# Low half of the normalised activations computed wholly on the Vector engine, with one progress semaphore; GpSimd kept to weight splitting

A Trainium2 kernel in raw Bass, reviewed for correctness before it was run.

## The reference

~~~python
import math
import jax, jax.numpy as jnp
from jax import lax
import numpy as np
D_MODEL = 1024
BATCH = 1
SEQ = 128
DEPTH = 2
DEC_BATCH = 1
DEC_SEQ = 512
PAST_LEN = 128
GRID_W = 64
N_ATT_LAYERS = (DEPTH + 1) // 2
N_SSD_LAYERS = DEPTH // 2
EPS = 1e-6
MIX_W = D_MODEL
DA_HEADS = 4
DA_HD = 64
DA_QK_W = DA_HEADS * 2 * DA_HD
DA_V_W = DA_HEADS * 2 * DA_HD
POOL_W = MIX_W - DA_V_W
POOL_WINDOWS = (2, 4, 8, 16)
POOL_GROUPS = 4
POOL_GC = POOL_W // POOL_GROUPS
ATT_IN_W = 2 * DA_QK_W + DA_V_W + POOL_W
Q_BLOCK = 128
ROPE_THETA = 10000.0
ROPE_NF = DA_HD // 4
SSD_DI = 2 * D_MODEL
SSD_HEADDIM = 64
SSD_HEADS = SSD_DI // SSD_HEADDIM
SSD_GROUPS = 4
SSD_STATE = 128
SSD_CONV = 3
SSD_CHUNK = 128
SSD_XBC_W = SSD_DI + 2 * SSD_GROUPS * SSD_STATE
SSD_IN_W = SSD_DI + SSD_XBC_W + 2 * SSD_HEADS
D_FF = 2816
FFN_CONV = 3
kernel_name = "hybrid_diffusion_diffattn_pool_ssd_step"
def rmsnorm(x, g):
    xf = x.astype(jnp.float32)
    y = xf * lax.rsqrt(jnp.mean(xf * xf, axis=-1, keepdims=True) + EPS)
    return (y * g.astype(jnp.float32)).astype(x.dtype)
def adaln(cvec, w, b):
    m = jax.nn.silu(cvec) @ w + b
    return jnp.split(m, 6, axis=-1)
def modulate(x, g, shift, scale):
    return rmsnorm(x, g) * (1 + scale[..., None, :]) + shift[..., None, :]
def dwconv_centered(x, w, b):
    k = w.shape[0]
    y = lax.conv_general_dilated(x, w[:, None, :].astype(x.dtype), window_strides=(1,),
                                 padding=[(k // 2, k - 1 - k // 2)],
                                 dimension_numbers=('NWC', 'WIO', 'NWC'),
                                 feature_group_count=x.shape[-1])
    return y + b
def axial_rope_tables(n_lat):
    rows = n_lat // GRID_W
    r, col = jnp.meshgrid(jnp.arange(rows, dtype=jnp.float32), jnp.arange(GRID_W, dtype=jnp.float32), indexing='ij')
    inv = ROPE_THETA ** (-jnp.arange(ROPE_NF, dtype=jnp.float32) / ROPE_NF)
    ang = jnp.stack([r.reshape(-1)[:, None] * inv, col.reshape(-1)[:, None] * inv], axis=1)
    return jnp.cos(ang), jnp.sin(ang)
def apply_axial_rope(x, cos, sin):
    shp = x.shape
    xr = x.astype(jnp.float32).reshape(shp[:-1] + (2, 2, ROPE_NF))
    x1, x2 = xr[..., 0, :], xr[..., 1, :]
    c = cos[None, :, None, None]
    s = sin[None, :, None, None]
    out = jnp.stack([x1 * c - x2 * s, x1 * s + x2 * c], axis=-2)
    return out.reshape(shp).astype(x.dtype)
def diff_attention(q, k, v, lam):
    b, lq = q.shape[:2]
    nb = lq // Q_BLOCK
    qb = jnp.moveaxis(q.reshape(b, nb, Q_BLOCK, DA_HEADS, 2, DA_HD), 1, 0)
    scale = DA_HD ** -0.5
    def block(qi):
        s = jnp.einsum('bqhcd,bkhcd->bhcqk', qi, k).astype(jnp.float32) * scale
        p = jax.nn.softmax(s, axis=-1)
        a = p[:, :, 0] - lam * p[:, :, 1]
        return jnp.einsum('bhqk,bkhe->bqhe', a.astype(v.dtype), v)
    o = lax.map(block, qb)
    return jnp.moveaxis(o, 0, 1).reshape(b, lq, DA_HEADS, 2 * DA_HD)
def multiscale_pool(x, w, scale):
    b, n, _ = x.shape
    xg = x.reshape(b, n, POOL_GROUPS, POOL_GC)
    cs = jnp.pad(jnp.cumsum(xg.astype(jnp.float32), axis=1), ((0, 0), (1, 0), (0, 0), (0, 0)))
    t = jnp.arange(n)
    pooled = []
    for gi, win in enumerate(POOL_WINDOWS):
        lo = jnp.clip(t - win // 2, 0, n)
        hi = jnp.clip(t + win // 2, 0, n)
        cg = cs[:, :, gi]
        mean = (cg[:, hi] - cg[:, lo]) / (hi - lo).astype(jnp.float32)[:, None]
        pooled.append(mean - xg[:, :, gi].astype(jnp.float32))
    pg = jnp.stack(pooled, axis=2).astype(x.dtype)
    y = jnp.einsum('bngc,gcd->bngd', pg, w)
    return y.reshape(b, n, POOL_W) * scale
def even_mixer(h, w_in, lam_vecs, subln_g, pool_w, pool_scale, w_out, lam_init, rope=None, ctx_k=None, ctx_v=None):
    b, n = h.shape[:2]
    proj = h @ w_in
    q, k, v, xpool = jnp.split(proj, [DA_QK_W, 2 * DA_QK_W, 2 * DA_QK_W + DA_V_W], axis=-1)
    q = q.reshape(b, n, DA_HEADS, 2, DA_HD)
    k = k.reshape(b, n, DA_HEADS, 2, DA_HD)
    v = v.reshape(b, n, DA_HEADS, 2 * DA_HD)
    if rope is None:
        q_att, k_all, v_all = q, k, v
    else:
        q_att = apply_axial_rope(q, *rope)
        k_all = jnp.concatenate([apply_axial_rope(k, *rope), ctx_k.astype(k.dtype)], axis=1)
        v_all = jnp.concatenate([v, ctx_v.astype(v.dtype)], axis=1)
    lv = lam_vecs.astype(jnp.float32)
    lam = jnp.exp(jnp.sum(lv[0] * lv[1])) - jnp.exp(jnp.sum(lv[2] * lv[3])) + lam_init
    o = diff_attention(q_att, k_all, v_all, lam)
    o = rmsnorm(o, subln_g) * (1 - lam_init)
    pool_out = multiscale_pool(xpool, pool_w, pool_scale)
    out = jnp.concatenate([o.reshape(b, n, DA_V_W), pool_out], axis=-1) @ w_out
    return out, k, v
def ssd_chunked(x, dt, a, bm, cm, init_state):
    b, n = x.shape[:2]
    nc = n // SSD_CHUNK
    r = SSD_HEADS // SSD_GROUPS
    xc = x.astype(jnp.float32).reshape(b, nc, SSD_CHUNK, SSD_GROUPS, r, SSD_HEADDIM)
    dtc = dt.reshape(b, nc, SSD_CHUNK, SSD_GROUPS, r)
    bc = bm.astype(jnp.float32).reshape(b, nc, SSD_CHUNK, SSD_GROUPS, SSD_STATE)
    cc = cm.astype(jnp.float32).reshape(b, nc, SSD_CHUNK, SSD_GROUPS, SSD_STATE)
    acs = jnp.cumsum(dtc * a.reshape(SSD_GROUPS, r), axis=2)
    seg = acs[:, :, :, None] - acs[:, :, None, :]
    lower = jnp.tril(jnp.ones((SSD_CHUNK, SSD_CHUNK), dtype=bool))[:, :, None, None]
    lmat = jnp.exp(jnp.where(lower, seg, -jnp.inf))
    cb = jnp.einsum('bcign,bcjgn->bcijg', cc, bc)
    wmat = cb[..., None] * lmat * dtc[:, :, None]
    y_diag = jnp.einsum('bcijgr,bcjgrp->bcigrp', wmat, xc)
    xw = (jnp.exp(acs[:, :, -1:] - acs) * dtc)[..., None] * xc
    chunk_states = jnp.einsum('bcjgn,bcjgrp->bcgrpn', bc, xw)
    chunk_decay = jnp.exp(acs[:, :, -1])
    def step(state, inp):
        cs_, dec = inp
        return state * dec[..., None, None] + cs_, state
    s0 = init_state.astype(jnp.float32).reshape(b, SSD_GROUPS, r, SSD_HEADDIM, SSD_STATE)
    final, starts = lax.scan(step, s0, (jnp.moveaxis(chunk_states, 1, 0), jnp.moveaxis(chunk_decay, 1, 0)))
    starts = jnp.moveaxis(starts, 0, 1)
    y_off = jnp.einsum('bcign,bcgrpn->bcigrp', cc, starts) * jnp.exp(acs)[..., None]
    y = (y_diag + y_off).reshape(b, n, SSD_HEADS, SSD_HEADDIM)
    return y, final.reshape(b, SSD_HEADS, SSD_HEADDIM, SSD_STATE)
def ssd_mixer(h, w_in, conv_w, conv_b, dt_bias, a_log, d_skip, norm_g, w_out, init_f=None, init_b=None):
    b, n = h.shape[:2]
    proj = h @ w_in
    z, xbc, dt = jnp.split(proj, [SSD_DI, SSD_DI + SSD_XBC_W], axis=-1)
    xbc = jax.nn.silu(dwconv_centered(xbc, conv_w, conv_b))
    xs, bm, cm = jnp.split(xbc, [SSD_DI, SSD_DI + SSD_GROUPS * SSD_STATE], axis=-1)
    xs = xs.reshape(b, n, SSD_HEADS, SSD_HEADDIM)
    bm = bm.reshape(b, n, SSD_GROUPS, SSD_STATE)
    cm = cm.reshape(b, n, SSD_GROUPS, SSD_STATE)
    dt = jax.nn.softplus(dt.astype(jnp.float32).reshape(b, n, 2, SSD_HEADS) + dt_bias.astype(jnp.float32))
    a = -jnp.exp(a_log.astype(jnp.float32))
    if init_f is None:
        init_f = jnp.zeros((b, SSD_HEADS, SSD_HEADDIM, SSD_STATE), jnp.float32)
        init_b = jnp.zeros((b, SSD_HEADS, SSD_HEADDIM, SSD_STATE), jnp.float32)
    y_f, s_f = ssd_chunked(xs, dt[:, :, 0], a[0], bm, cm, init_f)
    y_b, s_b = ssd_chunked(jnp.flip(xs, 1), jnp.flip(dt[:, :, 1], 1), a[1], jnp.flip(bm, 1), jnp.flip(cm, 1), init_b)
    y = y_f + jnp.flip(y_b, 1) + xs.astype(jnp.float32) * d_skip.astype(jnp.float32)[:, None]
    y = y.reshape(b, n, SSD_DI) * jax.nn.silu(z.astype(jnp.float32))
    y = rmsnorm(y, norm_g).astype(h.dtype)
    return y @ w_out, s_f, s_b
def conv_ffn(h, w_up, conv_w, conv_b, w_down):
    u = dwconv_centered(h @ w_up, conv_w, conv_b)
    g, v = jnp.split(u, 2, axis=-1)
    return (jax.nn.silu(g) * v) @ w_down
def setup_inputs(seed: int = 0) -> dict:
    key = jax.random.key(seed)
    ks = iter(jax.random.split(key, 48))
    def nrm(shape, scale):
        return jax.random.normal(next(ks), shape, jnp.float32) * scale
    def gain(shape):
        return 1.0 + nrm(shape, 0.05)
    def dt_bias(shape):
        dt = jnp.exp(jax.random.uniform(next(ks), shape, jnp.float32, math.log(1e-3), math.log(1e-1)))
        return dt + jnp.log(-jnp.expm1(-dt))
    d = D_MODEL
    return {
        "x_prompt": nrm((BATCH, SEQ, d), 1.0),
        "x_sample": nrm((DEC_BATCH, DEC_SEQ, d), 1.0),
        "cache_k": nrm((DEC_BATCH, N_ATT_LAYERS, PAST_LEN, DA_HEADS, 2, DA_HD), 1.0),
        "cache_v": nrm((DEC_BATCH, N_ATT_LAYERS, PAST_LEN, DA_HEADS, 2 * DA_HD), 1.0),
        "state_ssm_fwd": nrm((DEC_BATCH, N_SSD_LAYERS, SSD_HEADS, SSD_HEADDIM, SSD_STATE), 0.1),
        "state_ssm_bwd": nrm((DEC_BATCH, N_SSD_LAYERS, SSD_HEADS, SSD_HEADDIM, SSD_STATE), 0.1),
        "c": nrm((DEC_BATCH, d), 1.0),
        "c_ctx": nrm((d,), 1.0),
        "ada_w": nrm((DEPTH, d, 6 * d), 0.5 * d ** -0.5),
        "ada_b": nrm((DEPTH, 6 * d), 0.02),
        "norm_mix_g": gain((DEPTH, d)),
        "norm_ffn_g": gain((DEPTH, d)),
        "att_w_in": nrm((N_ATT_LAYERS, d, ATT_IN_W), d ** -0.5),
        "att_lambda": nrm((N_ATT_LAYERS, 4, DA_HD), 0.1),
        "att_subln_g": gain((N_ATT_LAYERS, 2 * DA_HD)),
        "pool_w": nrm((N_ATT_LAYERS, POOL_GROUPS, POOL_GC, POOL_GC), POOL_GC ** -0.5),
        "pool_scale": gain((N_ATT_LAYERS, POOL_W)),
        "att_w_out": nrm((N_ATT_LAYERS, MIX_W, d), MIX_W ** -0.5),
        "ssd_w_in": nrm((N_SSD_LAYERS, d, SSD_IN_W), d ** -0.5),
        "ssd_conv_w": nrm((N_SSD_LAYERS, SSD_CONV, SSD_XBC_W), SSD_CONV ** -0.5),
        "ssd_conv_b": nrm((N_SSD_LAYERS, SSD_XBC_W), 0.02),
        "ssd_dt_bias": dt_bias((N_SSD_LAYERS, 2, SSD_HEADS)),
        "ssd_a_log": jnp.log(jax.random.uniform(next(ks), (N_SSD_LAYERS, 2, SSD_HEADS), jnp.float32, 1.0, 16.0)),
        "ssd_d": gain((N_SSD_LAYERS, SSD_HEADS)),
        "ssd_norm_g": gain((N_SSD_LAYERS, SSD_DI)),
        "ssd_w_out": nrm((N_SSD_LAYERS, SSD_DI, d), SSD_DI ** -0.5),
        "ffn_w_up": nrm((DEPTH, d, 2 * D_FF), d ** -0.5),
        "ffn_conv_w": nrm((DEPTH, FFN_CONV, 2 * D_FF), FFN_CONV ** -0.5),
        "ffn_conv_b": nrm((DEPTH, 2 * D_FF), 0.02),
        "ffn_w_down": nrm((DEPTH, D_FF, d), D_FF ** -0.5),
        "final_norm_g": gain((d,)),
    }
def reference(x_prompt, x_sample, cache_k, cache_v, state_ssm_fwd, state_ssm_bwd, c, c_ctx,
              ada_w, ada_b, norm_mix_g, norm_ffn_g,
              att_w_in, att_lambda, att_subln_g, pool_w, pool_scale, att_w_out,
              ssd_w_in, ssd_conv_w, ssd_conv_b, ssd_dt_bias, ssd_a_log, ssd_d, ssd_norm_g, ssd_w_out,
              ffn_w_up, ffn_conv_w, ffn_conv_b, ffn_w_down, final_norm_g):
    rope = axial_rope_tables(x_sample.shape[1])
    xp, xs = x_prompt, x_sample
    k_new, v_new, sf_new, sb_new = [], [], [], []
    for l in range(DEPTH):
        i = l // 2
        mod_p = adaln(c_ctx, ada_w[l], ada_b[l])
        mod_s = adaln(c, ada_w[l], ada_b[l])
        hp = modulate(xp, norm_mix_g[l], mod_p[0], mod_p[1])
        hs = modulate(xs, norm_mix_g[l], mod_s[0], mod_s[1])
        if l % 2 == 0:
            lam_init = 0.8 - 0.6 * math.exp(-0.3 * l)
            att = (att_w_in[i], att_lambda[i], att_subln_g[i], pool_w[i], pool_scale[i], att_w_out[i])
            mp, kp, vp = even_mixer(hp, *att, lam_init)
            ms = even_mixer(hs, *att, lam_init, rope=rope, ctx_k=cache_k[:, i], ctx_v=cache_v[:, i])[0]
            k_new.append(kp)
            v_new.append(vp)
        else:
            ssd = (ssd_w_in[i], ssd_conv_w[i], ssd_conv_b[i], ssd_dt_bias[i], ssd_a_log[i], ssd_d[i], ssd_norm_g[i], ssd_w_out[i])
            mp, sf, sb = ssd_mixer(hp, *ssd)
            ms = ssd_mixer(hs, *ssd, init_f=state_ssm_fwd[:, i], init_b=state_ssm_bwd[:, i])[0]
            sf_new.append(sf.astype(x_prompt.dtype))
            sb_new.append(sb.astype(x_prompt.dtype))
        xp = xp + mod_p[2][..., None, :] * mp
        xs = xs + mod_s[2][..., None, :] * ms
        ffn = (ffn_w_up[l], ffn_conv_w[l], ffn_conv_b[l], ffn_w_down[l])
        xp = xp + mod_p[5][..., None, :] * conv_ffn(modulate(xp, norm_ffn_g[l], mod_p[3], mod_p[4]), *ffn)
        xs = xs + mod_s[5][..., None, :] * conv_ffn(modulate(xs, norm_ffn_g[l], mod_s[3], mod_s[4]), *ffn)
    y_prompt = rmsnorm(xp, final_norm_g)
    y_sample = rmsnorm(xs, final_norm_g)
    new_cache_k = jnp.stack(k_new, axis=1)
    new_cache_v = jnp.stack(v_new, axis=1)
    new_state_fwd = jnp.stack(sf_new, axis=1)
    new_state_bwd = jnp.stack(sb_new, axis=1)
    return (y_prompt, y_sample, new_cache_k, new_cache_v, new_state_fwd, new_state_bwd)
_drawn_inputs = setup_inputs
def setup_inputs(seed=0):
    import zlib
    import numpy as np
    out = dict(_drawn_inputs(seed))
    spreads = {}
    factors = {'norm_ffn_g': 2.833,
     'att_lambda': 8.0,
     'att_subln_g': 3.959,
     'pool_scale': 3.889,
     'ssd_d': 8.0,
     'ssd_norm_g': 4.206,
     'ffn_conv_b': 6.999,
     'state_ssm_fwd': 4.248,
     'state_ssm_bwd': 4.895}
    for name, (base, spread) in spreads.items():
        noise = np.random.default_rng([zlib.crc32(name.encode()), seed]).standard_normal(out[name].shape)
        drawn = base * np.exp(spread * noise) if base else spread * noise
        out[name] = __import__('jax').numpy.asarray(drawn.astype(out[name].dtype))
    for name, factor in factors.items():
        out[name] = (out[name] * factor).astype(out[name].dtype)
    return out
~~~

## The kernel before

This version passed the check below.

Parts that the change does not touch are left out, as marked.

~~~python
import math
from contextlib import ExitStack
import numpy as np
import concourse.bass as bass
from concourse import mybir
F32 = mybir.dt.float32
F32R = mybir.dt.float32r
ALU = mybir.AluOpType
ACT = mybir.ActivationFunctionType
AXX = mybir.AxisListType.X
P = 128
D = 1024
KD = D // P
NP_, NS = 128, 512
W = NP_ + 1 + NS + 1
HALF = W // 4 * 2 + 2
HALVES = (slice(0, HALF), slice(HALF, W))
S0 = NP_ + 1
CHUNKS = 1 + NS // P
HEADS = 4
HD = 64
KEYS = NS + P
FF = 2816
FT = FF // P
PARTS = ((0, 8), (8, 8), (16, 6))
DI = 2048
GROUPS = 4
GH = 8
EPS = 1e-6
LAM_INIT = 0.8 - 0.6 * math.exp(0.0)
POOL_WINDOWS = (2, 4, 8, 16)
T_A, T_B, T_F0 = 0, 16, 24
FFN_TILES = 2 * FT + 3 * KD
T_E = T_F0 + FFN_TILES
T_O = T_E + 40
T_F1 = T_O + 16
T_END = T_F1 + FFN_TILES
A_B, A_E, A_O = T_B, T_E, T_O
A_F1 = A_O + 8
END = 229344
def chunk_col(c):
    return 0 if c == 0 else S0 + (c - 1) * P
PARAM_ROWS = (("c_ctx", 8), ("c", 8), ("norm_mix_g", 16), ("norm_ffn_g", 16), ("pool_scale", 4), ("att_subln_g", 1),
              ("ada_b", 96), ("ssd_norm_g", 16), ("ssd_conv_w", 72), ("ssd_conv_b", 24), ("ffn_conv_w", 264),
              ("ffn_conv_b", 88))
PARAM_AT = {}
# ... lines 47 to 50 left out
N_PARAM = _n
PARAM_TILES = -(-N_PARAM // P)
N_PAR_DMA = sum((PARAM_AT[n_] + r_ - 1) // P - PARAM_AT[n_] // P + 1 for n_, r_ in PARAM_ROWS)
# ... lines 54 to 79 left out
ATT = att_schedule()
OUT_FIRST = (0, 1, 2, 4, 5, 6, 3, 7)
ATT_READER = {"rotq": "dve", "rotk": "dve", "trk": "act", "trv": "act", "S": "act", "T": "act", "PV": "act",
# ... lines 83 to 93 left out
ATT_USE, ATT_END = uses_of(ATT, ATT_READER, lambda ev: [ev + (0,), ev + (1,)] if ev[0] == "S" else [ev])
# ... lines 95 to 135 left out
SSD = ssd_schedule()
SSD_READER = {"dtT": "dve", "sum": "dve", "acsT": "act", "trB": "act", "trx": "act", "init": "act", "csb": "dve", "csf": "dve", "cb": "dve", "yd": "dve",
              "yo": "dve", "yT": "dve", "stT": "act"}
SSD_USE, SSD_END = uses_of(
    SSD, SSD_READER,
    lambda ev: [ev + (0,), ev + (1,)] if ev[0] in ("sum", "acsT", "trB", "trx", "yo", "stT") else [ev])
G_AT = {ev: i + 1 for i, ev in enumerate(ev for ev in ATT if ev[0] in ("rbO", "pool"))}
# ... lines 143 to 146 left out
CS_LIST = [ev for ev in SSD if ev[0] in ("csb", "csf")]
CS_AT = {ev: i for i, ev in enumerate(CS_LIST)}
# ... lines 149 to 164 left out
def build(nc, A, O):
    with ExitStack() as ctx:
# ... lines 167 to 225 left out
        diag = a("diag", [P, CHUNKS, P])
        tn = [a(f"tn{i}", [P, W]) for i in range(2)]
        cg, cv, sg, hm = (a(n, [P, W]) for n in ("cg", "cv", "sg", "hm"))
        rbs = a("rbs", [P, W])
# ... lines 230 to 247 left out
        a = phase(x_at)
        rope = a("rope", [P, 2, NS])
        inv_n = a("inv_n", [P, NP_ + NS])
        qz = a("qz", [P, 2, NP_ + NS])
        kT = a("kT", [P, NP_ + KEYS])
        v_tok = [a(f"v_tok{i}", [P, CHUNKS + 1, P]) for i in range(2)]
        q_raw, k_raw, v_raw = (a(n, [P, W]) for n in ("q_raw", "k_raw", "v_raw"))
# ... lines 255 to 261 left out
        pmul = a("pmul", [P, W])
        rtmp = pmul[:, 0:NS]
        o_sb = a("o_sb", [P, W])
        o_sq = a("o_sq", [P, W])
# ... lines 266 to 275 left out
        R = a("R", [P, 2, GH, P])
# ... lines 277 to 294 left out
        scr_x = nc.dram_tensor("scr_x", (P, KD, W), F32, kind="Internal").ap()
        scr_acs = nc.dram_tensor("scr_acs", (CHUNKS, 64, P), F32, kind="Internal").ap()
        ps = ctx.enter_context(nc.psum_tensor("ps", [P, 8 * 512], F32))
# ... lines 298 to 302 left out
        def sem(name):
            return ctx.enter_context(nc.semaphore(name))
# ... lines 305 to 322 left out
        memset_done = sem("memset_done")
        xt_ps = sem("xt_ps")
        xt_done = sem("xt_done")
        wdt_hi_done = sem("wdt_hi_done")
        lam_e = sem("lam_e")
        abc_done = sem("abc_done")
        lam_s = sem("lam_s")
        ada_hi_done = sem("ada_hi_done")
        ada_split = sem("ada_split")
        ada_mm = sem("ada_mm")
        ada_rows = sem("ada_rows")
        ada_cols = sem("ada_cols")
        mod_done = sem("mod_done")
        sq_added = sem("sq_added")
        y_added = sem("y_added")
        sq_ready = sem("sq_ready")
        ss_done = sem("ss_done")
        ms_done = sem("ms_done")
        root_done = sem("root_done")
        diag_done = sem("diag_done")
        rb_done = sem("rb_done")
        t_done = sem("t_done")
        h_hi_done = sem("h_hi_done")
        h_ready = sem("h_ready")
        h_ready_odd = sem("h_ready_odd")
        shifted = sem("shifted")
        att_mm = sem("att_mm")
        att_free_act = sem("att_free_act")
        att_free_dve = sem("att_free_dve")
        q_roped = sem("q_roped")
        k_roped = sem("k_roped")
        smax = sem("smax")
        att_a = sem("att_a")
        o_sqd = sem("o_sqd")
        o_root = sem("o_root")
        o_dg = sem("o_dg")
        o_hi = sem("o_hi")
        pool_y = sem("pool_y")
        pool_hi = sem("pool_hi")
        g_ready = sem("mix_ready")
        ffn_id = sem("ffn_id")
        ffn_silu = sem("ffn_silu")
        hm_done = sem("hm_done")
        ffn_hi = sem("ffn_hi")
        f_ready = sem("ffn_ready")
        dtT_mm = sem("dtT_mm")
        dtT_copied = sem("dtT_copied")
        dt_xb = sem("dt_xb")
        dt_exp = sem("dt_exp")
        da_done = sem("da_done")
# ... lines 373 to 382 left out
        seg_exp = sem("seg_exp")
        W_done = sem("W_done")
        y_done = sem("y_done")
        yn_hi = sem("yn_hi")
        y_ready = sem("y_ready")
        y_sqd = sem("y_sqd")
        y_ss = sem("y_ss")
        yr_ms = sem("yr_ms")
        yr_root = sem("yr_root")
        yr_dg = sem("yr_dg")
        yr_rb = sem("yr_rb")
        fin_ps = sem("fin_ps")
        fin_y = sem("fin_y")
        so_x = sem("so_x")
        da_read = sem("da_read")
        pmat_in = sem("pmat_in")
        y_stored = [sem("y_stored0"), sem("y_stored1")]
        block = ctx.enter_context(nc.Block())
        def pcol(name, i=0):
            return par[:, PARAM_AT[name] + i:PARAM_AT[name] + i + 1]
        def modc(layer, j, k, s):
            i = layer * 48 + j * 8 + k
            return mod[:, i, s:s + 1]
        def h_done(n, k):
            return (h_ready, h_ready_odd)[k % 2], 4 * n + k // 2 + 1
        def sums(n):
            return sums0[:, :] if n == 0 else sums_[:, :]
        def acc_free(a_):
            ends = acc_ends[a_]
            return (acc_free_act if ends[0] == "act" else acc_free_dve), ends[1]
        acc_ends, count = [], {"act": 0, "dve": 0}
        for a_ in range(A_F1 + FFN_TILES):
            who = "dve"
            if a_ < 12 or (A_E <= a_ < A_O and (a_ - A_E) % 10 >= 6):
                who = "act"
            count[who] += 1
            acc_ends.append((who, count[who]))
        def dve_accs(a_):
            assert acc_ends[a_][0] == "dve"
            return acc_ends[a_][1]
        def y_squares(k):
            return y_sums[:, :] if k == 0 else (y_sq if k < 12 else y_sq_end)[k % 2][:, 0:W]
        def att_end(key):
            who, n = ATT_END[ATT_USE[key]]
            return (att_free_act if who == "act" else att_free_dve), n
        def ssd_end(key):
            who, n = SSD_END[SSD_USE[key]]
            return (ssd_free_act if who == "act" else ssd_free_dve), n
        def att_col(t):
# ... lines 432 to 447 left out
        ADA_F = 20
        ADA_B = ((8, 9), (10, 11), (12, 13), (14, 15), (16,), (17,), (18,), (19,))
        ADA_PAIRS = (8, 6, 0)
        def ada_bufs(s, half=None):
            j = s % 2 if half is None else half
            if half is None and s < 8:
                return ada0[s % 5], ada_hi[j], ada0_lo[s % 5], tn[j]
            return ada1[j], ada_hi[j], ada1_lo[j], ada_row[j]
        def ada_landed(s, half=None):
            if half is None and s < 8:
                return ada0_in[s % 5], 16 * (s // 5 + 1)
            return (ada1_in[s % 2], 16 * ((s - 8) // 2 + 1)) if half is None else \
                (ada1_in[half], 8 * (s + (2 - half)) - 64)
        @block.sync
        def _(sp):
# ... lines 463 to 500 left out
                sp.dma_start(raw[slot][:, 0:k, :], src).then_inc(raw_in[slot], 16)
            sp.dma_start(consts[:, :], A["tables"][:, 0:4 * P]).then_inc(consts_in, 16)
            sp.dma_start(pick[0:4, 0:2], A["pick"]).then_inc(consts_in, 16)
            assert param_rows() == N_PAR_DMA
            ada(0)
            for c in range(CHUNKS):
                src = A["x_prompt"][0] if c == 0 else A["x_sample"][0, (c - 1) * P:c * P, :]
                sp.dma_start(x_in[:, c, :], src).then_inc(x_dma, 16)
            for s in range(1, 5):
                ada(s)
            sp.dma_start(lam_in[:, :, :], A["att_lambda"][0].partition_broadcast(P)).then_inc(bcast_in, 16)
            sp.dma_start(dtb_bc[:, :], A["ssd_dt_bias"][0].rearrange("a b -> (a b)").partition_broadcast(P)
                         ).then_inc(bcast_in, 16)
            sp.dma_start(a_bc[:, :], A["ssd_a_log"][0].rearrange("a b -> (a b)").partition_broadcast(P)
                         ).then_inc(bcast_in, 16)
            sp.dma_start(d_bc[:, :], A["ssd_d"][0].partition_broadcast(P)).then_inc(bcast_in, 16)
            sp.dma_start(pmat[:, :, :], A["pool_w"][0].rearrange("g c d -> c g d")).then_inc(pmat_in, 16)
            sp.dma_start(wdt[:, :, :], w_ssd[:, :, DI + 3072:DI + 3072 + 64]).then_inc(wdt_in, 16)
            for t in range(4):
                load(t, t, w_att[:, :, att_col(t):att_col(t) + P])
            for s in range(5, 9):
                ada(s)
            sp.wait_ge(xt_done, KD)
            sp.dma_start(scr_x, xT[:, :, :]).then_inc(x_spilled, 16)
            for k in (6, 7):
                sp.wait_ge(*h_done(0, k))
            sp.wait_ge(x_spilled, 16)
            sp.dma_start(rope[:, :, :], A["tables"][:, 4 * P:4 * P + 2 * NS].rearrange("p (a b) -> p a b", a=2)
                         ).then_inc(rope_in, 16)
            sp.dma_start(ck_in[:, :, :], A["cache_k"][0, 0].rearrange("t h c d -> t h (c d)")).then_inc(ck_dma, 16)
            sp.dma_start(inv_n[:, :], A["inv_n"][0].partition_broadcast(P)).then_inc(inv_in, 16)
            for h in range(2):
                sp.dma_start(v_tok[h][:, CHUNKS, :], A["cache_v"][0, 0, :, h, :]).then_inc((cv_dma0, cv_dma1)[h], 16)
            for t in range(4, 16):
                load(t % 4, t, w_att[:, :, att_col(t):att_col(t) + P])
                if t % 3 == 2 and t < 14:
                    h = t // 3 - 1
                    sp.wait_ge(*att_end(("trv", h)))
                    sp.dma_start(O["new_cache_v"][0, 0, :, h, :], v_tok[h % 2][:, 0, :]).then_inc(v_stored, 16)
                    sp.wait_ge(*att_end(("trk", h)))
                    sp.dma_start(O["new_cache_k"][0, 0, :, h, :, :].rearrange("t c d -> t (c d)"), k_out[:, :]
                                 ).then_inc(k_stored, 16)
                if t in (9, 12):
                    h = 2 + (t - 9) // 3
                    sp.wait_ge(*att_end(("PV", h - 2, 4)))
                    sp.dma_start(v_tok[h % 2][:, CHUNKS, :], A["cache_v"][0, 0, :, h, :]
                                 ).then_inc((cv_dma0, cv_dma1)[h % 2], 16)
            for t in range(16, 20):
                load(t % 4, t, w_ao[:, :, (t - 16) * P:(t - 15) * P])
                if t == 17:
# ... lines 551 to 569 left out
            def ffn(l, t0):
                for p, (m0, n) in enumerate(PARTS):
                    first = 2 * m0 + 8 * p + t0
                    def two_pairs(i):
# ... lines 574 to 594 left out
                    else:
                        with sp.Fori(0, 2) as i:
                            for j in range(4):
                                load(j, down + 4 * i + j, w_dn[l][:, m0:m0 + n, bass.ds((4 * i + j) * P, P)], n)
            ffn(0, T_F0)
            def row_loads(n, d_):
                g, c = divmod(n, CHUNKS)
# ... lines 602 to 607 left out
            def state_loads(g):
                if g:
                    sp.wait_ge(ssd_mm, SSD_USE[("init", g - 1, 1)] + 1)
                for d_, name in enumerate(("state_ssm_fwd", "state_ssm_bwd")):
                    src = A[name][0, 0, g * GH:(g + 1) * GH].rearrange("(q r) p n -> (r p) q n", r=2)
                    sp.dma_start(st_in[:, d_, :, :], src).then_inc(st_in_dma, 16)
            def state_stores(g):
                for d_, name in enumerate(("new_state_fwd", "new_state_bwd")):
                    dst = O[name][0, 0, g * GH:(g + 1) * GH].rearrange("(q r) p n -> (r p) q n", r=2)
                    sp.wait_ge(*ssd_end(("stT", g, d_)))
# ... lines 618 to 629 left out
            LEAD = 5
            for e in range(40):
                load(e % 4, T_E + e, w_ssd[:, :, ssd_col(e):ssd_col(e) + P])
                if e == 3:
                    sp.wait_ge(acc_free_dve, dve_accs(A_E - 1))
# ... lines 635 to 653 left out
            with sp.Fori(1, 4) as i:
                for j in range(4):
                    load(j, T_O + 4 * i + j, w_so[:, (j // 2) * 8:(j // 2) * 8 + 8, bass.ds((2 * i + j % 2) * P, P)])
            ffn(1, T_F1)
            sp.wait_ge(f_ready, 2 * FT)
            sp.dma_start(fg_bc[:, :], A["final_norm_g"].partition_broadcast(P)).then_inc(fg_in, 16)
            for c in range(CHUNKS):
                dst = O["y_prompt"][0] if c == 0 else O["y_sample"][0, (c - 1) * P:c * P, :]
                sp.wait_ge(fin_y, c + 1)
                sp.dma_start(dst, y_out[c % 2][:, :]).then_inc(y_stored[c % 2], 16)
            sp.wait_ge(y_stored[0], 48)
            sp.wait_ge(y_stored[1], 32)
            sp.wait_ge(k_stored, 64)
            sp.wait_ge(v_stored, 64)
            sp.wait_ge(st_stored, 128)
        @block.gpsimd
        def _(pool):
            nc.gpsimd.memset(ones[:, :], 1.0).then_inc(ones_done, 1)
            def split(j, t, i, k):
                loads, before = 16 * (i + 1), t - 1
                if not isinstance(t, int):
                    loads, before = (nc.snap(v, bass.OrderedEngineSet([pool.engine])) for v in (loads, before))
                pool.wait_ge(ones_done, 1)
                pool.wait_ge(raw_in[j], loads)
                if not (isinstance(t, int) and t < 2):
                    pool.wait_ge(mm_done, before)
                nc.gpsimd.tensor_scalar(w_hi[j % 2][:, 0:k, :], raw[j][:, 0:k, :], 1.0, None, ALU.mult
                                        ).then_inc(w_hi_done, 1)
                pool.wait_ge(w_hi_done, t + 1)
                nc.gpsimd.tensor_tensor(w_lo[j % 2][:, 0:k, :], raw[j][:, 0:k, :], w_hi[j % 2][:, 0:k, :].bitcast(F32),
                                        ALU.subtract).then_inc(w_split, 1)
            def norm_low(n, t):
                for j in range(2):
                    split(j, t + j, t // 4, KD)
                for k in range(1, KD, 2):
                    pool.wait_ge(h_hi_done, 8 * n + k + 1)
                    ranges = (slice(0, NP_), slice(S0, S0 + NS))
                    for s_, cols in enumerate(ranges):
                        ins = nc.gpsimd.tensor_scalar(tn[1][:, cols], tn[1][:, cols],
                                                      modc(n // 2, 3 * (n % 2), k, s_), None, ALU.add)
                    ins.then_inc(shifted, 1)
                    pool.wait_ge(shifted, 4 * n + k // 2 + 1)
                    for cols in ranges:
                        ins = nc.gpsimd.tensor_tensor(h_lo[:, k, cols], tn[1][:, cols],
                                                      h_hi[:, k, cols].bitcast(F32), ALU.subtract)
                    ins.then_inc(h_ready_odd, 1)
                for j in range(2, 4):
                    split(j, t + j, t // 4, KD)
            def splits(t0, t1, k=KD):
                with pool.Fori(t0 // 4, t1 // 4) as i:
                    for j in range(4):
                        split(j, 4 * i + j, i, k)
            last = PARTS[2][1]
            norm_low(0, 0)
            splits(4, T_F0)
            norm_low(1, T_F0)
            splits(T_F0 + 4, T_E - 8)
            splits(T_E - 8, T_E, last)
            norm_low(2, T_E)
            splits(T_E + 4, T_F1)
            norm_low(3, T_F1)
            splits(T_F1 + 4, T_END - 8)
            splits(T_END - 8, T_END, last)
        @block.tensor
        def _(pe):
            mm, tr = nc.tensor.matmul, nc.tensor.transpose
            def steps(t, slot, aslot, x_hi, x_lo, ks, k_of=lambda k: k, first=True, last=True, n=KD, ready=None):
                out = acc(aslot)
                for k in ks:
                    if ready is not None:
                        ready(k)
                    for i, (w, x) in enumerate(((w_hi, x_hi), (w_hi, x_lo), (w_lo, x_hi))):
                        for cols in HALVES:
                            ins = mm(out[:, cols], w[slot][:, k, :], x[:, k_of(k), cols],
                                     start=first and k == 0 and i == 0, stop=last and k == n - 1 and i == 2)
                return ins
            def begin(t, a_):
                pe.wait_ge(w_split, t + 1)
                if isinstance(a_, int):
                    if a_ >= 2:
                        pe.wait_ge(*acc_free(a_ - 2))
            def h_wait(n):
                return lambda k: pe.wait_ge(*h_done(n, k))
            def ada_step(s, half=None):
                _, hi, lo, _ = ada_bufs(s, half)
                pe.wait_ge(ada_split, s + 1)
# ... lines 740 to 747 left out
                ins.then_inc(ada_mm, 1)
            def ada_turn(s, half=None, b=5):
                row = ada_bufs(s, half)[3]
                pe.wait_ge(ada_rows, s + 1)
# ... lines 752 to 797 left out
            def out_first(ks):
                for k in ks:
                    pe.wait_ge(g_ready, G_AT[("rbO", k) if k < 4 else ("pool", k - 4)])
                    if k == OUT_FIRST[0]:
                        begin(T_B, A_B)
                    for i, (w, x) in enumerate(((w_hi, g_hi), (w_hi, g_lo), (w_lo, g_hi))):
                        for cols in HALVES:
                            ins = mm(acc(0)[:, cols], w[0][:, k, :], x[:, k, cols],
                                     start=k == OUT_FIRST[0] and i == 0, stop=k == OUT_FIRST[-1] and i == 2)
                return ins
            for ev in ATT:
                kind = ev[0]
                if kind == "mm":
# ... lines 811 to 813 left out
                    if t == 0 and q == 3:
                        pe.wait_ge(x_spilled, 16)
                    ins = steps(t, t % 2, t % 2, h_hi, h_lo, (2 * q, 2 * q + 1), ready=h_wait(0) if t == 0 else None)
                    if q == 3:
                        ins.then_inc(mm_done, 1)
# ... lines 819 to 907 left out
            def ffn(l, t0, a0):
                n_ = 2 * l + 1
                for p, (m0, n) in enumerate(PARTS):
                    tp, ap = t0 + 2 * m0 + 8 * p, a0 + 2 * m0 + 8 * p
                    s0 = ADA_F + 16 * p
                    def pair(i, peeled, ada):
                        for half in range(2):
# ... lines 915 to 917 left out
                            steps(t, half, half, h_hi, h_lo, range(KD),
                                  ready=h_wait(n_) if peeled and p == 0 and half == 0 else None
                                  ).then_inc(mm_done, 1)
                            if ada:
# ... lines 922 to 936 left out
                    def down(i, peeled):
                        for half in range(2):
                            t = td + 2 * i + half
                            pe.wait_ge(w_split, t + 1)
                            pe.wait_ge(acc_free_dve, dve_accs(ad) + 2 * i + half - 2)
                            ready = (lambda k: pe.wait_ge(f_ready, FT * l + m0 + k + 1)) if peeled and half == 0 else None
                            steps(t, half, half, g_hi, g_lo, range(n), n=n, ready=ready).then_inc(mm_done, 1)
                    down(0, True)
# ... lines 945 to 967 left out
            for ev in SSD:
                kind = ev[0]
                if kind == "mm":
# ... lines 971 to 974 left out
                    for k in range(4 * q, 4 * q + 4):
                        if e == 0:
                            pe.wait_ge(*h_done(2, k))
                        ins = steps(t, e % 2, e % 2, h_hi, h_lo, (k,))
                        if e == 0:
# ... lines 980 to 1115 left out
        def _(act):
            A_ = nc.scalar.activation
            step = Steps(act, act_step)
            SCALE = HD ** -0.5
# ... lines 1120 to 1124 left out
            A_(svec4[:, :, 0:2], svec[:, :, :], ACT.Copy).then_inc(svec_done, 1)
            def ada_high(s, half=None):
                raw_, hi, _, _ = ada_bufs(s, half)
                act.wait_ge(*ada_landed(s, half))
# ... lines 1129 to 1134 left out
            for k in range(KD):
                act.wait_ge(xt_ps, k + 1)
                b = 4 if k % 2 == 0 else 2
                A_(xT[:, k, 0:NP_], bank(b, P), ACT.Copy)
                A_(xT[:, k, S0:S0 + NS], bank(b + 1), ACT.Copy).then_inc(xt_done, 1)
                act.wait_ge(xt_done, k + 1)
                if k >= 3:
                    act.wait_ge(sq_added, k - 2)
                A_(sq[k % 2][:, :] if k else sums(0), xT[:, k, :], ACT.Square).then_inc(sq_ready, 1)
            def norm(n):
# ... lines 1145 to 1147 left out
                for k in range(KD):
                    act.wait_ge(t_done, 8 * n + k + 1)
                    for s_, cols in enumerate((slice(0, NP_), slice(S0, S0 + NS))):
                        ins = A_(h_hi[:, k, cols], tn[k % 2][:, cols], ACT.Identity, bias=modc(l, j, k, s_))
                    ins.then_inc(h_hi_done, 1)
            for s in range(1, 8):
                ada_high(s)
# ... lines 1155 to 1164 left out
            for ev in ATT:
# ... lines 1166 to 1211 left out
                elif kind == "PV":
# ... lines 1213 to 1218 left out
                    if j == 4:
                        act.wait_ge(*att_end(ev))
                        A_(o_sq[:, 0:NP_], o_sb[:, 0:NP_], ACT.Square)
                        A_(o_sq[:, S0:S0 + NS], o_sb[:, S0:S0 + NS], ACT.Square).then_inc(o_sqd, 1)
                elif kind == "ssO":
                    act.wait_ge(*att_end(ev))
# ... lines 1225 to 1303 left out
            def y_high(k):
                if k == 0:
                    act.wait_ge(mm_done, T_E + 40)
                act.wait_ge(*ssd_end(("yT", k // 4, 4)))
                A_(y_hi[:, k, :], yg[:, k, :], ACT.Copy, scale=pcol("ssd_norm_g", k)).then_inc(yn_hi, 1)
# ... lines 1309 to 1314 left out
            for ev in SSD:
                kind = ev[0]
                if kind == "mm":
# ... lines 1318 to 1321 left out
                    g, i = divmod(e, 10)
                    act.wait_ge(mm_done, T_E + e + 1)
                    if what == "z":
                        A_(yg[:, m, :], acc(e % 2), ACT.Silu).then_inc(acc_free_act, 1)
# ... lines 1326 to 1355 left out
                elif kind in ("trB", "trx"):
                    for i in range(2):
                        b = ssd_wait(ev + (i,))
                        cs = slice(1, CHUNKS) if i == 0 else slice(0, 1)
                        dst = b_tok[g % 2][:, cs, :] if kind == "trB" else \
                            x_tok[g % 2][:, cs, ev[2] * P:(ev[2] + 1) * P]
# ... lines 1362 to 1400 left out
            norm(3)
            ffn(1, T_F1, A_F1)
            act.wait_ge(ms_done, 5)
            A_(small[:, 8:13], small[:, 0:5], ACT.Sqrt).then_inc(root_done, 1)
        @block.vector
        def _(dve):
# ... lines 1407 to 1409 left out
            RANGES = ((0, slice(0, NP_)), (1, slice(S0, S0 + NS)))
            f32 = lambda ap: ap.bitcast(F32)
            step(nc.vector.memset(xT[:, :, NP_:S0], 0.0))
            step(nc.vector.memset(xT[:, :, W - 1:W], 0.0))
            def h_zeros():
                for t_ in (h_hi, h_lo):
                    step(nc.vector.memset(t_[:, :, NP_:S0].bitcast(F32), 0.0))
                    step(nc.vector.memset(t_[:, :, W - 1:W].bitcast(F32), 0.0))
                step.wait()
# ... lines 1419 to 1422 left out
            cp(par[:, 512:N_PARAM], bank(5, N_PARAM - 512)).then_inc(par_done, 1)
            def ada_low(s, half=None):
                raw_, hi, lo, _ = ada_bufs(s, half)
                dve.wait_ge(ada_hi_done, s + 1)
                tt(lo[:, :, :], raw_[:, :, :], f32(hi[:, :, :]), ALU.subtract).then_inc(ada_split, 1)
            def ada_row_out(s, half=None):
                dve.wait_ge(ada_mm, s + 1)
                cp(ada_bufs(s, half)[3][0:4, 0:2 * P], bank(6, 2 * P)[0:4, :]).then_inc(ada_rows, 1)
# ... lines 1431 to 1452 left out
                if not (isinstance(m, int) and m == 1):
                    dve.wait_ge(sq_added, m + (7 * n - 1))
                tt(sums(n), sums(n), buf[:, :], ALU.add).then_inc(sq_added, 1)
            def norm(n):
                inv_root(n)
                if n in (0, 3):
                    h_zeros()
                tt(diag[:, :, :], bc(ident, 1, CHUNKS), bc(small[:, 48:53], 2, P), ALU.mult).then_inc(diag_done, 1)
                dve.wait_ge(rb_done, n + 1)
                l, j = n // 2, 3 * (n % 2)
                def low(k):
                    dve.wait_ge(h_hi_done, 8 * n + k + 1)
                    for s_, cols in RANGES:
                        ins = stt(h_lo[:, k, cols], tn[k % 2][:, cols], modc(l, j, k, s_), f32(h_hi[:, k, cols]),
                                  ALU.add, ALU.subtract)
                        (step(ins) if s_ == 0 else ins.then_inc(h_ready, 1))
                for k in range(KD):
                    if k >= 2:
                        dve.wait_ge(*h_done(n, k - 2))
                    for s_, cols in RANGES:
                        rbp = bank(4, P) if s_ == 0 else bank(5)
                        ins = stt(tn[k % 2][:, cols], xT[:, k, cols], gain1[:, n, k, s_:s_ + 1], rbp, ALU.mult,
                                  ALU.mult)
                        (step(ins) if s_ == 0 else ins.then_inc(t_done, 1))
                    if k % 2:
                        low(k - 1)
            dve.wait_ge(svec_done, 2)
            step(tt(svec4[:, :, 2:4], svec[:, :, :], f32(svec4[:, :, 0:2]), ALU.subtract))
            ada_low(0)
            ada_row_out(0)
            for k in range(1, KD):
                add_square(0, k, sq[k % 2])
            ada_low(1)
            dve.wait_ge(bcast_in, 64)
            step(tt(lam_in[:, 0, :], lam_in[:, 0, :], lam_in[:, 1, :], ALU.mult))
            step(tt(lam_in[:, 2, :], lam_in[:, 2, :], lam_in[:, 3, :], ALU.mult))
            step.wait()
            step(nc.vector.tensor_reduce(small[:, 16:17], lam_in[:, 0, :], AXX, ALU.add))
            nc.vector.tensor_reduce(small[:, 17:18], lam_in[:, 2, :], AXX, ALU.add).then_inc(lam_s, 1)
            for s in range(1, 8):
                if s < 7:
                    ada_low(s + 1)
                ada_row_out(s)
                mod_evac(s - 1, 0)
            mod_evac(7, 0)
            dve.wait_ge(wdt_hi_done, 1)
            step(tt(wdt_lo[:, :, :], wdt[:, :, :], f32(wdt_hi[:, :, :]), ALU.subtract))
            gains(0, 8)
            step(ts(small[:, 22:23], pcol("att_subln_g"), 1.0 - LAM_INIT, None, ALU.mult))
            step.wait()
            norm(0)
            dve.wait_ge(abc_done, 1)
            step(ts(a_bc[:, :], a_bc[:, :], -1.0, None, ALU.mult))
            dve.wait_ge(lam_e, 1)
            step(tt(small[:, 20:21], small[:, 19:20], small[:, 18:19], ALU.subtract))
            step.wait()
            step(ts(small[:, 21:22], small[:, 20:21], -LAM_INIT, None, ALU.add))
            step.wait()
            dve.wait_ge(x_spilled, 16)
# ... lines 1512 to 1515 left out
            for t_ in (pooled, o_nrm):
                step(nc.vector.memset(t_[:, NP_:S0], 0.0))
                step(nc.vector.memset(t_[:, W - 1:W], 0.0))
            step.wait()
# ... lines 1520 to 1523 left out
            for ev in ATT:
                kind = ev[0]
                if kind == "mm":
# ... lines 1527 to 1529 left out
                    if t >= 12:
# ... lines 1531 to 1533 left out
                        if g:
                            step.wait()
                        step(cp(pb[0][:, 8:8 + NP_], src[:, 0:NP_]))
                        cp(pb[0][:, 152:152 + NS], src[:, S0:S0 + NS]).then_inc(acc_free_dve, 1)
                        dve.wait_ge(acc_free_dve, dve_accs(t))
                        s_, lo_ = pb[0], 0
# ... lines 1540 to 1549 left out
                        if g:
                            dve.wait_ge(att_mm, ATT_USE[("pool", g - 1)] + 1)
                        step(tt(pooled[:, 0:NP_], s_[:, 8:8 + NP_], inv_n[:, 0:NP_], ALU.mult))
                        step(tt(pooled[:, S0:S0 + NS], s_[:, 152:152 + NS], inv_n[:, NP_:], ALU.mult))
                        step.wait()
                        step(tt(pooled[:, 0:NP_], pooled[:, 0:NP_], pb[0][:, 8:8 + NP_], ALU.subtract))
                        tt(pooled[:, S0:S0 + NS], pooled[:, S0:S0 + NS], pb[0][:, 152:152 + NS], ALU.subtract
                           ).then_inc(pool_y, 1)
                        dve.wait_ge(pool_y, g + 1)
                    continue
                if kind in ("rotq", "rotk"):
# ... lines 1561 to 1564 left out
                    src = q_raw if kind == "rotq" else k_raw
                    sam = src[:, S0:S0 + NS]
                    step.wait()
                    tt(rtmp, bank(b), rope[:, 1, :], ALU.mult).then_inc(att_free_dve, 1)
# ... lines 1569 to 1577 left out
                    else:
                        dve.wait_ge(att_mm, ATT_USE[("trk", h)] + 1)
                        step(cp(kT[:, 0:P], src[:, 0:P]))
                        step.wait()
                        step(tt(kT[:, P:P + NS], sam, rtmp, ALU.add))
                        step.wait()
                        nc.vector.memset(small[:, 61:62], 0.0).then_inc(k_roped, 1)
                elif kind == "S":
                    _, h, j = ev
                    for c in range(2):
# ... lines 1588 to 1591 left out
                        step.wait()
                        ts(small[:, i:i + 1], small[:, 54 + c:55 + c], -HD ** -0.5, None, ALU.mult
                           ).then_inc(smax, 1)
                elif kind == "mix":
# ... lines 1596 to 1602 left out
                    if j % 2 in t_before:
                        dve.wait_ge(att_mm, t_before[j % 2] + 1)
                    step(ts(att[j % 2][:, 0:n], prob[j % 2][:, 0, 0:n], small[:, 56:57], None, ALU.mult))
                    step.wait()
                    stt(att[j % 2][:, 0:n], prob[j % 2][:, 1, 0:n], small[:, 58:59], att[j % 2][:, 0:n], ALU.mult,
# ... lines 1608 to 1621 left out
                elif kind == "rbO":
# ... lines 1623 to 1630 left out
                    dve.wait_ge(o_hi, h + 1)
                    tt(g_lo[:, h, :], o_nrm[:, :], f32(g_hi[:, h, :]), ALU.subtract).then_inc(g_ready, 1)
                elif kind == "pool":
                    g = ev[1]
                    b = att_wait(ev)
                    if g:
                        dve.wait_ge(g_ready, G_AT[("pool", g - 1)])
                    ts(pmul[:, :], bank(b, W, 512 - HALF), pcol("pool_scale", g), None, ALU.mult
                       ).then_inc(att_free_dve, 1)
                    dve.wait_ge(pool_hi, g + 1)
                    tt(g_lo[:, 4 + g, :], pmul[:, :], f32(g_hi[:, 4 + g, :]), ALU.subtract).then_inc(g_ready, 1)
            def col(t_, m):
                return t_[:, m, :] if isinstance(m, int) else t_[:, bass.ds(m, 1), :]
# ... lines 1644 to 1670 left out
            def ffn(l, t0, a0):
                wc = PARAM_AT["ffn_conv_w"] + l * 132
                n_ = 2 * l + 1
                for p, (m0, n) in enumerate(PARTS):
# ... lines 1675 to 1679 left out
                    def pair(i, ada):
# ... lines 1681 to 1699 left out
                        dve.wait_ge(ffn_hi, i + (f0 + 1))
                        tt(col(g_lo, i), hm[:, :], f32(col(g_hi, i)), ALU.subtract).then_inc(f_ready, 1)
                    n_ada = ADA_PAIRS[p] if l == 0 else 0
                    pair(0, n_ada > 0)
# ... lines 1704 to 1776 left out
            for ev in SSD:
# ... lines 1778 to 1802 left out
                if kind == "sum":
# ... lines 1804 to 1807 left out
                    dve.wait_ge(*ssd_end(ev + (1,)))
                    tt(wst[:, :, :], dec[:, :, :], acs[:, :, :], ALU.subtract).then_inc(tot_w, 1)
                    nc.vector.memset(small[:, 60:61], 0.0).then_inc(acs_done, 1)
                    continue
# ... lines 1812 to 1943 left out
_INS = ["x_prompt", "x_sample", "cache_k", "cache_v", "state_ssm_fwd", "state_ssm_bwd", "c", "c_ctx", "ada_w",
# ... lines 1945 to 1947 left out
_OUTS = [("y_prompt", (1, NP_, D)), ("y_sample", (1, NS, D)), ("new_cache_k", (1, 1, NP_, HEADS, 2, HD)),
# ... lines 1949 to 1972 left out
PICK = np.array([[1, 0], [0, 1], [1, 0], [0, 1]], np.float32)
def kernel(**inputs):
# ... lines 1975 to 1979 left out
    for name, a in [(n, inputs[n]) for n in _INS] + [("tables", table), ("inv_n", inv_n), ("pick", PICK)]:
        a = np.ascontiguousarray(a)
        arrays[f"in_{name}"] = a
        A[name] = nc.dram_tensor(f"in_{name}", a.shape, mybir.dt.from_np(a.dtype), kind="ExternalInput").ap()
    for name, shape in _OUTS:
        O[name] = nc.dram_tensor(f"out_{name}", shape, F32, kind="ExternalOutput").ap()
# ... lines 1986 to 1989 left out
~~~

## The change

Each of the four norms produces an activation tensor split into a rounded high half (`h_hi`, ScalarE) and a residual low half (`h_lo`). Until now the Vector engine produced the even columns of `h_lo` and GpSimd the odd ones, with one ready semaphore each. This version gives all eight columns to the Vector engine, staggered one step behind the gain multiply, so that `h_ready` alone counts columns in order. GpSimd then only splits weight tiles, and its loops merge into longer runs.

~~~diff
--- before.py
+++ after.py
@@ -343,10 +343,8 @@
         rb_done = sem("rb_done")
         t_done = sem("t_done")
         h_hi_done = sem("h_hi_done")
         h_ready = sem("h_ready")
-        h_ready_odd = sem("h_ready_odd")
-        shifted = sem("shifted")
         att_mm = sem("att_mm")
         att_free_act = sem("att_free_act")
         att_free_dve = sem("att_free_dve")
         q_roped = sem("q_roped")
@@ -403,9 +401,9 @@
         def modc(layer, j, k, s):
             i = layer * 48 + j * 8 + k
             return mod[:, i, s:s + 1]
         def h_done(n, k):
-            return (h_ready, h_ready_odd)[k % 2], 4 * n + k // 2 + 1
+            return h_ready, 8 * n + k + 1
         def sums(n):
             return sums0[:, :] if n == 0 else sums_[:, :]
         def acc_free(a_):
             ends = acc_ends[a_]
@@ -521,10 +519,9 @@
             for s in range(5, 9):
                 ada(s)
             sp.wait_ge(xt_done, KD)
             sp.dma_start(scr_x, xT[:, :, :]).then_inc(x_spilled, 16)
-            for k in (6, 7):
-                sp.wait_ge(*h_done(0, k))
+            sp.wait_ge(*h_done(0, KD - 1))
             sp.wait_ge(x_spilled, 16)
             sp.dma_start(rope[:, :, :], A["tables"][:, 4 * P:4 * P + 2 * NS].rearrange("p (a b) -> p a b", a=2)
                          ).then_inc(rope_in, 16)
             sp.dma_start(ck_in[:, :, :], A["cache_k"][0, 0].rearrange("t h c d -> t h (c d)")).then_inc(ck_dma, 16)
@@ -681,39 +678,18 @@
                                         ).then_inc(w_hi_done, 1)
                 pool.wait_ge(w_hi_done, t + 1)
                 nc.gpsimd.tensor_tensor(w_lo[j % 2][:, 0:k, :], raw[j][:, 0:k, :], w_hi[j % 2][:, 0:k, :].bitcast(F32),
                                         ALU.subtract).then_inc(w_split, 1)
-            def norm_low(n, t):
-                for j in range(2):
-                    split(j, t + j, t // 4, KD)
-                for k in range(1, KD, 2):
-                    pool.wait_ge(h_hi_done, 8 * n + k + 1)
-                    ranges = (slice(0, NP_), slice(S0, S0 + NS))
-                    for s_, cols in enumerate(ranges):
-                        ins = nc.gpsimd.tensor_scalar(tn[1][:, cols], tn[1][:, cols],
-                                                      modc(n // 2, 3 * (n % 2), k, s_), None, ALU.add)
-                    ins.then_inc(shifted, 1)
-                    pool.wait_ge(shifted, 4 * n + k // 2 + 1)
-                    for cols in ranges:
-                        ins = nc.gpsimd.tensor_tensor(h_lo[:, k, cols], tn[1][:, cols],
-                                                      h_hi[:, k, cols].bitcast(F32), ALU.subtract)
-                    ins.then_inc(h_ready_odd, 1)
-                for j in range(2, 4):
-                    split(j, t + j, t // 4, KD)
             def splits(t0, t1, k=KD):
                 with pool.Fori(t0 // 4, t1 // 4) as i:
                     for j in range(4):
                         split(j, 4 * i + j, i, k)
             last = PARTS[2][1]
-            norm_low(0, 0)
-            splits(4, T_F0)
-            norm_low(1, T_F0)
-            splits(T_F0 + 4, T_E - 8)
+            for j in range(4):
+                split(j, j, 0, KD)
+            splits(4, T_E - 8)
             splits(T_E - 8, T_E, last)
-            norm_low(2, T_E)
-            splits(T_E + 4, T_F1)
-            norm_low(3, T_F1)
-            splits(T_F1 + 4, T_END - 8)
+            splits(T_E, T_END - 8)
             splits(T_END - 8, T_END, last)
         @block.tensor
         def _(pe):
             mm, tr = nc.tensor.matmul, nc.tensor.transpose
@@ -1473,10 +1449,11 @@
                         rbp = bank(4, P) if s_ == 0 else bank(5)
                         ins = stt(tn[k % 2][:, cols], xT[:, k, cols], gain1[:, n, k, s_:s_ + 1], rbp, ALU.mult,
                                   ALU.mult)
                         (step(ins) if s_ == 0 else ins.then_inc(t_done, 1))
-                    if k % 2:
+                    if k:
                         low(k - 1)
+                low(KD - 1)
             dve.wait_ge(svec_done, 2)
             step(tt(svec4[:, :, 2:4], svec[:, :, :], f32(svec4[:, :, 0:2]), ALU.subtract))
             ada_low(0)
             ada_row_out(0)
~~~

## The check

The check is the build for the chip, then a run in the instruction-level simulator with its race detector on. The run must end, and the outputs must be finite and agree with the reference within bounds. The ways it can end:

A. it passes
B. a data race: two accesses to the same memory (SBUF, PSUM or DRAM) that nothing orders, a PSUM bank conflict among them
C. a semaphore race: a wait that different increments can meet, or an increment or clear that is not ordered with a wait and can change what the wait sees
D. deadlock or hang: instructions wait on each other for ever, whether the build finds the cycle, the simulator stops, or the run times out
E. NaN or inf turns up in an output or on the way
F. wrong values: finite, but they differ from the reference by more than the check allows
G. a read of memory that was never written or still holds another tile's data, or an access out of bounds
H. the build refuses the kernel: no space, an operand or instruction that the hardware rules do not allow, or a check of the builder such as low-precision accumulation
I. the chip stops the program with an error

## The review, before the run

**Counts on `h_ready`.** Only `low(k)` on the Vector engine increments it, once per column, in the order 0 to 7. The body runs `low(k - 1)` for k = 1..7 and then `low(KD - 1)`, which is 8 increments per norm and 32 over four norms. `h_done(n, k)` now returns `8 * n + k + 1`, which is exactly the count after column k of norm n. A wait for it cannot be met by an earlier norm or by another engine.

**Self-wait before `tn` is used again.** At k ≥ 2 the loop waits `h_done(n, k - 2)` and then overwrites `tn[k % 2]`. `low(k - 2)` was issued in trip k-1. At k = 2 the wait is 8n+1, after `low(0)` in trip 1. At k = 7 it is 8n+6, after `low(5)` in trip 6. The Vector engine therefore never waits for something it has yet to issue.

The ScalarE read of the same `tn` is covered too: `low(k - 2)` first waits `h_hi_done` at `8 * n + k + 1` for its own k, so ScalarE has finished both ranges. This is the place that deserves the least trust, because two buffers now serve a lag of one where the old code paired columns. The numbers close.

**Cycle between Vector and ScalarE.** `low(k)` needs `h_hi_done`, which needs `t_done` for the same k, and that was issued earlier on the Vector engine. ScalarE waits only on `t_done` inside its loop. There is no cycle.

**Read after write on one engine.** The Trainium skill's page "VectorE: DVE Perf Modes" says that program order alone does not make this safe. Here `low(k)` reads `tn` behind the chain `t_done` → ScalarE → `h_hi_done`. Odd columns now use the instruction and ordering that the even ones already used. The first range carries only `step(ins)` and the second carries the counted increment, as in the passing version.

**`tn[1]`.** GpSimd used to add the shift into it in place. That write is gone, and `stt` computes `(tn + mod) - h_hi` without storing the sum. No later reader of the shifted value appears.

**`h_lo` odd columns.** Matmul readers wait through `h_wait(n)` or `h_done(2, k)`, both in terms of the new function. The old GpSimd writes were ordered by `h_hi_done`. The Vector engine waits on that as well and has its own history, so any earlier user of that memory is at least as well ordered.

**DMA over the `xT` area.** `rope`, `inv_n` and the rest are loaded after `sp.wait_ge(*h_done(0, KD - 1))`, that is `h_ready` ≥ 8, and `x_spilled`. Column 7's low part follows every `xT` read of norm 0. One wait now suffices because a single engine increments in order.

**GpSimd tile coverage.** T_F0 = 24, T_E = 92, T_F1 = 148, T_END = 216.
- Tiles 0–3 are peeled, and `splits(4, 84)` is trips 1..20.
- `splits(84, 92, last)` is trips 21 and 22 with 6 rows.
- `splits(92, 208)` is trips 23..51, and `splits(208, 216, last)` is trips 52 and 53.

Every tile appears once, with the same k and the same `raw_in` count `16 * (i + 1)`. All bounds divide by four. The peeled tiles 2 and 3 still wait `mm_done` ≥ 1 and ≥ 2.

**Lost ordering through GpSimd.** It touches only `ones`, `raw`, `w_hi` and `w_lo` now. Matmuls take `w_hi` and `w_lo` through `w_split`, and the split takes `raw_in` and `mm_done`. No norm work runs on GpSimd any more, so cycles through such work can only have been removed.

**PSUM.** Banks 4 and 5 are read by the gain multiply as before. The projection's first tile cannot finish until `h_ready` reaches 8.

**Numerics and operands.** The same `stt` form and dtypes as the even columns; both inputs start at partition 0.

**Remaining doubt.** A hidden line might still name `h_ready_odd` or wait on `h_ready` with the old factor of 4. Every visible consumer goes through `h_done`.

Chances: A 94%, B 2%, C 1%, D 1%, E 0.3%, F 0.7%, G 0.3%, H 0.5%, I 0.2%.
Forecast: A.

## The result

The version passed the check.

## Which parts matter

Each of these was run through the same check:

- the change without its part at lines 347 to 348 (from `h_ready_odd = sem("h_ready_odd")`) of the kernel before: passed the check
- the change without its part at lines 525 to 526 (from `for k in (6, 7):`) of the kernel before: passed the check

## Why

The change moves the odd columns of `h_lo` from GpSimd to the Vector engine, so one engine now writes all eight columns and one semaphore counts them. The version passed. Four places carried the risk.

**The count.** `low(k)` increments `h_ready` once, on its second range: `(step(ins) if s_ == 0 else ins.then_inc(h_ready, 1))`. The body calls `low(k - 1)` for k = 1..7, and `low(KD - 1)` follows the loop. That makes 8 increments per norm, in column order. `return h_ready, 8 * n + k + 1` is therefore the exact value after column k of norm n.

Three slips would have broken this; none of them was run:
- Keeping the condition `if k % 2:` would leave `low(1)` unissued. At k = 3 the Vector engine would wait for `h_ready` ≥ 2 in norm 0 with only `low(0)` behind it, and would block itself.
- Dropping the last call would leave norm 0 at 7. TensorE's wait for column 7, which needs 8, would stay open. The next increments come from norm 1, which stands later in the Vector engine's program than the attention work that needs TensorE.
- Keeping the old formula `4 * n + k // 2 + 1` on the single semaphore would let norm 0's readers of column 7 in after 4 of 8 columns, and the readers of later norms in before any column of their own norm.

**The two `tn` buffers.** Trip k writes `tn[k % 2]`, last read by `low(k - 2)`, which was issued in trip k-1. The wait `dve.wait_ge(*h_done(n, k - 2))` stands before the write and asks for 8n + k - 1, a count already on its way. ScalarE's read of the same buffer is covered, because `low(k - 2)` itself waited on `h_hi_done` for that column.

**The load over `xT`.** `sp.wait_ge(*h_done(0, KD - 1))` asks for `h_ready` ≥ 8. Column 7's low part follows its gain multiply through `t_done`, ScalarE and `h_hi_done`, and the earlier columns come before it on the same engine. The run that kept `for k in (6, 7):` also passed. With the new `h_done` that loop waits for 7 and then 8, so the first wait is implied by the second. In the old kernel the two waits were on different semaphores, and neither count implied the other.

**GpSimd's tile order.** With T_E = 92 and T_END = 216, tiles 0–3 are peeled. The loops then cover 4–83, 84–91, 92–207 and 208–215, with `last` rows on the two groups of eight. Every tile index appears once, with unchanged `raw_in` counts.

In the old kernel the odd columns had to come before the third split. Tile 2's split waits for `mm_done` ≥ 1, and tile 0's matmul needs all eight columns. With no norm work left on GpSimd, that placement no longer matters, and GpSimd may simply wait there.

The run that kept the declarations of `h_ready_odd` and `shifted` passed as well. Two semaphores that nothing uses did no harm here.

Both partial runs took out harmless tidying. No run took out a part that carries the ordering: the new `h_done`, the `if k:` condition or the final `low(KD - 1)`. The need for each of those rests on the counts above. The evidence also does not say whether the kernel became faster or slower.

## On a chip

The pass leaves open whether a reader that has seen `h_ready` also sees the first range of that column on a chip, since only the second range's instruction carries the increment; the even columns had this form before, and no chip run is shown. The pass also says nothing about time: by the Trainium skill's page "SBUF — State Buffer", a Vector instruction with two SBUF inputs contends with a GpSimd instruction that reads SBUF, and each `low` has two such inputs, which matters where it overlaps a weight split.

## The review in hindsight

The forecast was right. The deciding step was the trip-by-trip count of the self-wait: "At k = 2 the wait is 8n+1, after `low(0)` in trip 1. At k = 7 it is 8n+6, after `low(5)` in trip 6." Together with the next paragraph, on ScalarE's read, it closed both the danger of a Vector engine waiting for itself and the danger of overwriting a live `tn`.

The tile ranges with real numbers closed the GpSimd side, and the remark that one wait now suffices for the `xT` area agrees with the pass of the whole version, which has the single wait; the run that kept the pair shows only that the extra wait did no harm.

The remaining doubt was that a line left out still names `h_ready_odd`. The whole version removed that name and still built, so no line that runs during the build uses it. A leftover wait with the factor of 4 is made unlikely by the pass, which had the race detector on, but it is not shown absent.

The review did not say why the old code put the odd columns between the second and third split. That would have shown which constraint the merged loops no longer carry.

## What to carry to other kernels

When work shared by two engines goes back to one, recount the surviving semaphore from scratch: increments per round, the formula every waiter uses, and the last item of a staggered loop, which needs its own call after the loop. Check that an engine that waits on its own semaphore has already issued the instruction that will raise it. Once one compute engine makes every increment, in order, a wait for the last count includes the earlier counts, so several waits on that semaphore can become one, as in the whole version, which passed with one wait.
